# Relative-bias table replication moved from the sync queue to the scalar queue, and the first weight splits reordered against the first squares on the scalar and vector engines

A Trainium2 kernel in raw Bass, reviewed for correctness before it was run.

## The reference

~~~python
import math
import jax, jax.numpy as jnp
from jax import lax
import numpy as np
D_MODEL = 1024
BATCH = 1
SEQ = 512
DEPTH = 4
CHUNK = 64
N_META = 16
N_MIXERS = 3
N_POOL_LAYERS = (DEPTH + 2) // 3
N_DIFF_LAYERS = (DEPTH + 1) // 3
N_CONV_LAYERS = DEPTH // 3
POOL_WINDOWS = (2, 4, 8, 16)
POOL_GROUP = D_MODEL // len(POOL_WINDOWS)
DA_HEADS = 8
DA_HEAD_DIM = D_MODEL // (2 * DA_HEADS)
Q_BLOCK = 128
REL_BUCKETS = 32
REL_MAX_DIST = 128
CONV_WIDTH = 31
FFN_HIDDEN = ((8 * D_MODEL + 3 * 256 - 1) // (3 * 256)) * 256
RMS_EPS = 1e-6
LN_EPS = 1e-5
SUBLN_EPS = 1e-5
kernel_name = 'hybrid_pool_diffattn_conformer_trunk'
def rmsnorm(x, g, eps=RMS_EPS):
    xf = x.astype(jnp.float32)
    y = xf * lax.rsqrt(jnp.mean(xf * xf, axis=-1, keepdims=True) + eps)
    return (y * g.astype(jnp.float32)).astype(x.dtype)
def layernorm(x, g, b, eps=LN_EPS):
    xf = x.astype(jnp.float32)
    mu = jnp.mean(xf, axis=-1, keepdims=True)
    var = jnp.mean(jnp.square(xf - mu), axis=-1, keepdims=True)
    y = (xf - mu) * lax.rsqrt(var + eps)
    return (y * g.astype(jnp.float32) + b.astype(jnp.float32)).astype(x.dtype)
def chunk_id(pos):
    return jnp.where(pos < N_META, 0, 1 + (pos - N_META) // CHUNK)
def t5_bucket(rel):
    half = REL_BUCKETS // 2
    max_exact = half // 2
    offset = jnp.where(rel > 0, half, 0)
    n = jnp.abs(rel)
    log_ratio = jnp.log(jnp.maximum(n, 1).astype(jnp.float32) / max_exact) / math.log(REL_MAX_DIST / max_exact)
    large = jnp.minimum(max_exact + (log_ratio * (half - max_exact)).astype(jnp.int32), half - 1)
    return offset + jnp.where(n < max_exact, n, large)
def trailing_mean(xg, win):
    L = xg.shape[1]
    cs0 = jnp.pad(jnp.cumsum(xg.astype(jnp.float32), axis=1), ((0, 0), (1, 0), (0, 0)))
    lagged = jnp.pad(cs0, ((0, 0), (win, 0), (0, 0)))[:, 1:L + 1]
    count = jnp.minimum(jnp.arange(1, L + 1), win).astype(jnp.float32)[None, :, None]
    return (cs0[:, 1:] - lagged) / count
def pool_mixer(h, w, b, scale):
    B_, L, _ = h.shape
    groups = []
    for g, win in enumerate(POOL_WINDOWS):
        hg = h[..., g * POOL_GROUP:(g + 1) * POOL_GROUP]
        groups.append(trailing_mean(hg, win).astype(h.dtype) - hg)
    pooled = jnp.stack(groups, axis=2)
    mixed = jnp.einsum('blgc,gcd->blgd', pooled, w).reshape(B_, L, D_MODEL)
    return (mixed + b) * scale
def diff_attention(h, w_qkv, w_o, lq1, lk1, lq2, lk2, subln_g, rel_bias_table, lam_init):
    B_, L, _ = h.shape
    q, k, v = jnp.split(h @ w_qkv, 3, axis=-1)
    Lp = -(-L // Q_BLOCK) * Q_BLOCK
    pad = ((0, 0), (0, Lp - L), (0, 0))
    q = jnp.pad(q, pad).reshape(B_, Lp, DA_HEADS, 2, DA_HEAD_DIM)
    k = jnp.pad(k, pad).reshape(B_, Lp, DA_HEADS, 2, DA_HEAD_DIM)
    v = jnp.pad(v, pad).reshape(B_, Lp, DA_HEADS, 2 * DA_HEAD_DIM)
    f32 = jnp.float32
    lam = (jnp.exp(jnp.sum(lq1.astype(f32) * lk1.astype(f32)))
           - jnp.exp(jnp.sum(lq2.astype(f32) * lk2.astype(f32))) + lam_init)
    key_pos = jnp.arange(Lp, dtype=jnp.int32)
    key_chunk = chunk_id(key_pos)
    n_blk = Lp // Q_BLOCK
    qb = q.reshape(B_, n_blk, Q_BLOCK, DA_HEADS, 2, DA_HEAD_DIM).transpose(1, 0, 2, 3, 4, 5)
    scale = DA_HEAD_DIM ** -0.5
    def one_block(args):
        qi, blk = args
        q_pos = blk * Q_BLOCK + jnp.arange(Q_BLOCK, dtype=jnp.int32)
        s = jnp.einsum('bqhcd,bkhcd->bhcqk', qi, k).astype(f32) * scale
        bias = rel_bias_table.astype(f32)[t5_bucket(key_pos[None, :] - q_pos[:, None])]
        s = s + bias.transpose(2, 0, 1)[None, :, None]
        mask = key_chunk[None, :] <= chunk_id(q_pos)[:, None]
        p = jax.nn.softmax(jnp.where(mask, s, -jnp.inf), axis=-1)
        wts = p[:, :, 0] - lam * p[:, :, 1]
        return jnp.einsum('bhqk,bkhe->bqhe', wts.astype(v.dtype), v)
    o = lax.map(one_block, (qb, jnp.arange(n_blk, dtype=jnp.int32)))
    o = o.transpose(1, 0, 2, 3, 4).reshape(B_, Lp, DA_HEADS, 2 * DA_HEAD_DIM)[:, :L]
    o = rmsnorm(o, subln_g, SUBLN_EPS) * (1.0 - lam_init)
    return o.reshape(B_, L, D_MODEL) @ w_o
def conformer_conv(h, w_in, b_in, dw_w, dw_b, ln_g, ln_b, w_out, b_out):
    a, gate = jnp.split(h @ w_in + b_in, 2, axis=-1)
    u = a * jax.nn.sigmoid(gate)
    u = jnp.pad(u, ((0, 0), (CONV_WIDTH - 1, 0), (0, 0)))
    u = lax.conv_general_dilated(u, dw_w[:, None, :], window_strides=(1,), padding='VALID',
                                 dimension_numbers=('NWC', 'WIO', 'NWC'),
                                 feature_group_count=D_MODEL) + dw_b
    u = jax.nn.silu(layernorm(u, ln_g, ln_b))
    return u @ w_out + b_out
def swiglu_ffn(h, w_gate, w_up, w_down):
    return (jax.nn.silu(h @ w_gate) * (h @ w_up)) @ w_down
def _normal(k, shape, scale):
    return jax.random.normal(k, shape, jnp.float32) * scale
def setup_inputs(seed: int = 0) -> dict:
    key = jax.random.key(seed)
    ks = jax.random.split(key, 32)
    D, F = D_MODEL, FFN_HIDDEN
    return {
        'x': _normal(ks[0], (BATCH, SEQ, D), 1.0),
        'meta_tokens': _normal(ks[1], (N_META, D), 1.0),
        'norm_mix_g': 1.0 + _normal(ks[2], (DEPTH, D), 0.05),
        'norm_ffn_g': 1.0 + _normal(ks[3], (DEPTH, D), 0.05),
        'final_norm_g': 1.0 + _normal(ks[4], (D,), 0.05),
        'rel_bias_table': _normal(ks[5], (REL_BUCKETS, DA_HEADS), 0.5),
        'pool_w': _normal(ks[6], (N_POOL_LAYERS, len(POOL_WINDOWS), POOL_GROUP, POOL_GROUP), POOL_GROUP ** -0.5),
        'pool_b': _normal(ks[7], (N_POOL_LAYERS, D), 0.02),
        'pool_scale': 0.5 + _normal(ks[8], (N_POOL_LAYERS, D), 0.05),
        'attn_w_qkv': _normal(ks[9], (N_DIFF_LAYERS, D, 3 * D), D ** -0.5),
        'attn_w_o': _normal(ks[10], (N_DIFF_LAYERS, D, D), D ** -0.5),
        'attn_lambda_q1': _normal(ks[11], (N_DIFF_LAYERS, DA_HEAD_DIM), 0.1),
        'attn_lambda_k1': _normal(ks[12], (N_DIFF_LAYERS, DA_HEAD_DIM), 0.1),
        'attn_lambda_q2': _normal(ks[13], (N_DIFF_LAYERS, DA_HEAD_DIM), 0.1),
        'attn_lambda_k2': _normal(ks[14], (N_DIFF_LAYERS, DA_HEAD_DIM), 0.1),
        'attn_subln_g': 1.0 + _normal(ks[15], (N_DIFF_LAYERS, 2 * DA_HEAD_DIM), 0.05),
        'conv_w_in': _normal(ks[16], (N_CONV_LAYERS, D, 2 * D), D ** -0.5),
        'conv_b_in': _normal(ks[17], (N_CONV_LAYERS, 2 * D), 0.02),
        'conv_dw_w': _normal(ks[18], (N_CONV_LAYERS, CONV_WIDTH, D), CONV_WIDTH ** -0.5),
        'conv_dw_b': _normal(ks[19], (N_CONV_LAYERS, D), 0.02),
        'conv_ln_g': 1.0 + _normal(ks[20], (N_CONV_LAYERS, D), 0.05),
        'conv_ln_b': _normal(ks[21], (N_CONV_LAYERS, D), 0.02),
        'conv_w_out': _normal(ks[22], (N_CONV_LAYERS, D, D), D ** -0.5),
        'conv_b_out': _normal(ks[23], (N_CONV_LAYERS, D), 0.02),
        'ffn_w_gate': _normal(ks[24], (DEPTH, D, F), D ** -0.5),
        'ffn_w_up': _normal(ks[25], (DEPTH, D, F), D ** -0.5),
        'ffn_w_down': _normal(ks[26], (DEPTH, F, D), F ** -0.5),
    }
def reference(x, meta_tokens, norm_mix_g, norm_ffn_g, final_norm_g, rel_bias_table,
              pool_w, pool_b, pool_scale,
              attn_w_qkv, attn_w_o, attn_lambda_q1, attn_lambda_k1, attn_lambda_q2, attn_lambda_k2, attn_subln_g,
              conv_w_in, conv_b_in, conv_dw_w, conv_dw_b, conv_ln_g, conv_ln_b, conv_w_out, conv_b_out,
              ffn_w_gate, ffn_w_up, ffn_w_down):
    B_ = x.shape[0]
    meta = jnp.broadcast_to(meta_tokens[None].astype(x.dtype), (B_, N_META, D_MODEL))
    h = jnp.concatenate([meta, x], axis=1)
    for i in range(DEPTH):
        mixer, j = i % N_MIXERS, i // N_MIXERS
        y = rmsnorm(h, norm_mix_g[i])
        if mixer == 0:
            y = pool_mixer(y, pool_w[j], pool_b[j], pool_scale[j])
        elif mixer == 1:
            lam_init = 0.8 - 0.6 * math.exp(-0.3 * i)
            y = diff_attention(y, attn_w_qkv[j], attn_w_o[j], attn_lambda_q1[j], attn_lambda_k1[j],
                               attn_lambda_q2[j], attn_lambda_k2[j], attn_subln_g[j], rel_bias_table, lam_init)
        else:
            y = conformer_conv(y, conv_w_in[j], conv_b_in[j], conv_dw_w[j], conv_dw_b[j],
                               conv_ln_g[j], conv_ln_b[j], conv_w_out[j], conv_b_out[j])
        h = h + y
        h = h + swiglu_ffn(rmsnorm(h, norm_ffn_g[i]), ffn_w_gate[i], ffn_w_up[i], ffn_w_down[i])
    return rmsnorm(h[:, N_META:], final_norm_g)
_drawn_inputs = setup_inputs
def setup_inputs(seed=0):
    import zlib
    import numpy as np
    out = dict(_drawn_inputs(seed))
    spreads = {}
    factors = {'conv_b_in': 6.062, 'conv_dw_b': 3.624, 'conv_ln_b': 6.416, 'conv_b_out': 4.35}
    for name, (base, spread) in spreads.items():
        noise = np.random.default_rng([zlib.crc32(name.encode()), seed]).standard_normal(out[name].shape)
        drawn = base * np.exp(spread * noise) if base else spread * noise
        out[name] = __import__('jax').numpy.asarray(drawn.astype(out[name].dtype))
    for name, factor in factors.items():
        out[name] = (out[name] * factor).astype(out[name].dtype)
    return out
~~~

## The kernel before

This version passed the check below.

Parts that the change does not touch are left out, as marked.

~~~python
import math
from contextlib import ExitStack
import numpy as np
import concourse.bass as bass
from concourse import mybir
F32 = mybir.dt.float32
F32R = mybir.dt.float32r
I32 = mybir.dt.int32
ALU = mybir.AluOpType
ACT = mybir.ActivationFunctionType
ds = bass.ds
P = 128
D = 1024
SEQ = 512
META = 16
TOK = META + SEQ
HALF = TOK // 2
NB = D // P
PAIRS = NB // 2
NF = 2816 // P
HEADS = 8
HEAD_DIM = 64
BUCKETS = 32
MAX_DIST = 128
CHUNK = 64
TAPS = 31
TENSOR_TAPS = 13
UPAD = TAPS - 1
WINDOWS = (2, 4, 8, 16)
PADW = META + TOK
QT = SEQ // P
RMS_EPS, LN_EPS, SUBLN_EPS = 1e-6, 1e-5, 1e-5
LAM_INIT = 0.8 - 0.6 * math.exp(-0.3 * 1)
SLOT = 1024
SLOTS = 4
DOWN_SPLIT = (6, 6, 5, 5)
MASKED = -1e30
LOWEST = -3e38
RSQRT_SEED = 0x5F3759DF
REL0 = -(TOK - 1)
REL_N = P - REL0
REL_PITCH = 656
# ... lines 43 to 45 left out
ROWS = 64
(R_POOL0, R_FFN0, R_ATTN, R_FFN1, R_CONV, R_LN, R_FFN2, R_POOL3, R_FFN3, R_FINAL) = range(10)
SUMS_OF_PAIRS = (R_POOL0, R_LN)
SUMS_OF_SQUARES = (R_FFN0, R_FFN3)
(H_IN, H_POOL0, H_FFN0, H_ATTN, H_FFN1, H_CONV, H_FFN2, H_POOL3, H_FFN3) = range(9)
(Y_POOL0, Y_FFN0, Y_ATTN, Y_FFN1, Y_CONV, Y_FFN2, Y_POOL3, Y_FFN3) = range(8)
POOL_ORDER = (3, 0, 1, 2)
def t5_bucket(rel):
    half, exact = BUCKETS // 2, BUCKETS // 4
    n = abs(rel)
    if n >= exact:
        ratio = np.log(np.float32(n) / np.float32(exact)) / np.float32(math.log(MAX_DIST / exact))
        n = min(exact + int(np.float32(ratio * np.float32(half - exact))), half - 1)
    return n + (half if rel > 0 else 0)
def bucket_runs():
    runs = []
# ... lines 62 to 68 left out
def plan():
    cols, first = [], {}
    def phase(name, sizes):
        first[name] = len(cols)
        cols.extend(sizes)
        assert len(cols) % SLOTS == 0
    for layer in range(4):
        if layer in (0, 3):
# ... lines 77 to 84 left out
        phase(f"down{layer}", [n * P for n in DOWN_SPLIT] * NB)
    return cols, first
class Placer:
    def __init__(self, nc, offset, end):
# ... lines 89 to 94 left out
class Memory:
    def __init__(self, nc, ctx):
# ... lines 97 to 99 left out
        ctx.enter_context(nc.sbuf_tensor("arena", [P, words], F32))
# ... lines 101 to 130 left out
        self.table = new("table", [HEADS, BUCKETS])
        self.rel = new("rel", [HEADS, REL_PITCH])
        self.x_square = new("x_square", [P, NB * TOK])
        self.pool_z = new("pool_z", [P, 2, PADW])
        self.pool_s0 = new("pool_s0", [P, 2, PADW])
# ... lines 136 to 205 left out
class Semaphores:
    def __init__(self, sem):
# ... lines 208 to 210 left out
        self.table_in = sem("table_in")
        self.rel_out = sem("rel_out")
        self.bias_in = sem("bias_in")
        self.gain_in = sem("gain_in")
# ... lines 215 to 217 left out
        self.consts_ready = sem("consts_ready")
        self.rel_ready = sem("rel_ready")
        self.rows_turned = sem("rows_turned")
        self.lam_sums = sem("lam_sums")
# ... lines 222 to 224 left out
        self.tile_used = sem("tile_used")
        self.h_ready = sem("h_ready")
        self.sumsq_ready = sem("sumsq_ready")
        self.token_sums = sem("token_sums")
# ... lines 229 to 294 left out
def trunk(nc, a, out):
    cols, first = plan()
    tiles = len(cols)
    ctx = ExitStack()
    with ctx:
        m = Memory(nc, ctx)
        s = Semaphores(lambda name: ctx.enter_context(nc.semaphore(name)))
        raw_in = [ctx.enter_context(nc.semaphore(f"raw_in{i}")) for i in range(SLOTS)]
        ps = ctx.enter_context(nc.psum_tensor("ps", [P, 8, 512], F32))
        rel_dram = nc.dram_tensor("rel_scratch", [HEADS, P, REL_PITCH], F32, kind="Internal").ap()
# ... lines 305 to 310 left out
        def banks(b, half):
            return ps[:, b, 0:SEQ] if half == SEQ else ps[:, b:b + 2, 0:half]
        block = ctx.enter_context(nc.Block())
        @block.sync
        def _(sp):
            for i in range(QT):
                sp.dma_start(m.x_rows[:, i, :], a["x"][0, i * P:(i + 1) * P, :]).then_inc(s.x_in, 16)
            sp.dma_start(m.meta_rows[:, :], a["meta_tokens"]).then_inc(s.x_in, 16)
            sp.wait_ge(s.vec_zeroed, 1)
            for row, name in ((ROW_MIX, "norm_mix_g"), (ROW_FFN, "norm_ffn_g"), (ROW_POOL_B, "pool_b"),
                              (ROW_POOL_S, "pool_scale"), (ROW_DWB, "conv_dw_b"), (ROW_LNG, "conv_ln_g"),
                              (ROW_LNB, "conv_ln_b"), (ROW_CONV_OUT, "conv_b_out")):
                n = a[name].shape[0]
                sp.dma_start(m.vec_rows[row:row + n, :], a[name]).then_inc(s.vec_in, 16)
            sp.dma_start(m.vec_rows[ROW_CONV_IN:ROW_CONV_IN + 2, :],
                         a["conv_b_in"].rearrange("o (r n) -> (o r) n", r=2)).then_inc(s.vec_in, 16)
            sp.dma_start(m.vec_rows[ROW_DW:ROW_DW + TAPS, :], a["conv_dw_w"][0]).then_inc(s.vec_in, 16)
            sp.dma_start(m.vec_rows[ROW_SUBLN:ROW_SUBLN + 1, 0:P], a["attn_subln_g"]).then_inc(s.vec_in, 16)
            def load(off, i, per, src, at_col, width):
                slot = off % SLOTS
                sp.dma_start(m.w_raw[:, slot, at_col:at_col + width].rearrange("p (k c) -> p k c", k=src.shape[1]),
                             src).then_inc(raw_in[slot], 16)
            def free(off, i, per):
                if off >= SLOTS:
                    sp.wait_ge(s.lo_ready, off + i * per - SLOTS + 1)
            def columns(w, rows0, n_rows, c):
                return w[rows0:rows0 + n_rows, ds(c, P)].rearrange("(k p) c -> p k c", p=P)
            def load_pool(name, j):
                for n, g in enumerate(POOL_ORDER):
                    free(first[name] + n, 0, 0)
                    load(first[name] + n, 0, 0, a["pool_w"][j, g].rearrange("(k p) c -> p k c", p=P), 0, 512)
            def load_pairs(name, w0, w1, n):
                t0 = first[name]
                with sp.Fori(0, n // 2) as i:
                    for c in range(4):
                        free(t0 + c, i, 4)
                        load(t0 + c, i, 4, columns((w0, w1)[c % 2], 0, D, i * (2 * P) + (c // 2) * P), 0, SLOT)
            def load_out(name, w, split, per_round):
                t0 = first[name]
                per = per_round * len(split)
                with sp.Fori(0, NB // per_round) as i:
                    for c in range(per):
                        k0, n = sum(split[:c % len(split)]), split[c % len(split)]
                        free(t0 + c, i, per)
                        load(t0 + c, i, per, columns(w, k0 * P, n * P, i * (per_round * P) + (c // len(split)) * P),
                             0, n * P)
            def load_ffn(layer):
                load_pairs(f"up{layer}", a["ffn_w_gate"][layer], a["ffn_w_up"][layer], NF)
                load_out(f"down{layer}", a["ffn_w_down"][layer], DOWN_SPLIT, 2)
            load_pool("pool0", 0)
            for n, name in enumerate(("attn_lambda_q1", "attn_lambda_k1", "attn_lambda_q2", "attn_lambda_k2")):
                sp.dma_start(m.lam_rows[:, n, :], a[name].to_broadcast([P, HEAD_DIM])).then_inc(s.lam_in, 16)
            with nc.allow_non_contiguous_dma(reason="256 values, once"):
                sp.dma_start(m.table[:, :], a["rel_bias_table"].rearrange("b h -> h b")).then_inc(s.table_in, 16)
            sp.wait_ge(s.rel_ready, 1)
            sp.dma_start(rel_dram, m.rel[:, :].rearrange("h (o n) -> h o n", o=1).to_broadcast([HEADS, P, REL_PITCH]))\
                .then_inc(s.rel_out, 16)
            sp.wait_ge(s.rel_out, 16)
            load_ffn(0)
            t0 = first["attn"]
            w = a["attn_w_qkv"][0]
            with sp.Fori(0, HEADS) as i:
                for c, (k0, n, c0) in enumerate(((0, 8, 0), (0, 8, D), (0, 4, 2 * D), (4, 4, 2 * D))):
                    free(t0 + c, i, 4)
                    load(t0 + c, i, 4, columns(w, k0 * P, n * P, i * P + c0), 0, n * P)
            load_out("attn_out", a["attn_w_o"][0], (8,), 4)
            load_ffn(1)
            w = a["conv_w_in"][0]
            load_pairs("conv_in", w[:, 0:D], w[:, D:2 * D], NB)
            load_out("conv_out", a["conv_w_out"][0], (8,), 4)
            load_ffn(2)
            load_pool("pool3", 1)
            load_ffn(3)
            sp.wait_ge(s.tile_used, tiles)
            sp.dma_start(m.gain_rows[:, :], a["final_norm_g"].rearrange("(o n) -> o n", o=1).to_broadcast([P, D]))\
                .then_inc(s.gain_in, 16)
            for i in range(QT):
                sp.wait_ge(s.out_ready, i + 1)
                sp.dma_start(out[0, i * P:(i + 1) * P, :], m.out_rows[:, i, :]).then_inc(s.out_done, 16)
            sp.wait_ge(s.out_done, 16 * QT)
        @block.gpsimd
        def _(pool):
            pool.memset(m.vec_rows[:, :], 0.0).then_inc(s.vec_zeroed, 1)
            pool.memset(m.ident[:, :], 0.0)
            pool.memset(m.ones[:, :], 1.0)
            for t in range(META):
                pool.memset(m.inv_count[:, t:t + 1], 1.0 / (t + 1))
            padded = (m.pool_z, m.pool_s0, m.pool_s1, m.wide_z, m.wide_s0, m.wide_s1)
            for t in padded:
                pool.memset(t[:, :, 0:META], 0.0)
            pool.drain()
            pool.affine_select(out=m.ident[:, :], in_=m.ident[:, :], compare_op=ALU.not_equal, fill=1.0, base=0,
                               pattern=[[-1, P]], channel_multiplier=1).then_inc(s.consts_ready, 1)
            def sum_squares(r, hn):
                wait(pool, s.token_sums, r)
                wait(pool, s.rstd_sums, r)
                pool.memset(m.sumsq[:, :], 0.0)
                pool.drain()
                with pool.Fori(0, NB) as d:
                    if r in SUMS_OF_SQUARES:
                        pool.wait_ge(s.square_ready, d + (squares_before(r) + 1))
                        square = blk(m.x_square, d)
                    else:
                        pool.wait_ge(s.h_ready, d + (NB * hn + 1))
                        pool.tensor_tensor(m.square[:, :], blk(m.h, d), blk(m.h, d), ALU.mult)
                        pool.drain()
                        square = m.square[:, :]
                    pool.tensor_tensor(m.sumsq[:, :], m.sumsq[:, :], square, ALU.add).then_inc(s.sumsq_ready, 1)
                    pool.drain()
            def sum_windows(which):
                pool.wait_ge(s.pool_read, 4 * which + 1)
                src = m.wide_z
# ... lines 423 to 431 left out
            pool.wait_ge(s.table_in, 16)
            pool.memset(m.rel[:, REL_N:], 0.0)
            for i0, n, b in bucket_runs():
                last = pool.tensor_copy(m.rel[:, i0:i0 + n], m.table[:, b:b + 1].to_broadcast([HEADS, n]))
            pool.drain().then_inc(s.rel_ready, 1)
            sum_windows(0)
            sum_squares(R_FFN0, H_POOL0)
            sum_squares(R_ATTN, H_FFN0)
            pool.wait_ge(s.tile_used, first["attn"])
            pool.wait_ge(s.rel_out, 16)
            pool.dma_start(m.bias[:, :].rearrange("p (h n) -> p h n", h=HEADS),
                           bass.AP(rel_dram.tensor, -REL0 - BIAS0, [[REL_PITCH - 1, P], [P * REL_PITCH, HEADS], [1, TOK]]))\
                .then_inc(s.bias_in, 16)
            pool.memset(m.weights_meta[:, :], 0.0)
# ... lines 446 to 452 left out
            def scale_rows(hd):
# ... lines 454 to 466 left out
                pool.tensor_tensor(m.o_rows[:, :, :], m.o_rows[:, :, :],
                                   r.rearrange("p (j o) -> p j o", o=1).to_broadcast([P, 5, P]), ALU.mult)\
                    .then_inc(s.o_scaled, 1)
            with pool.Fori(1, HEADS) as hd:
# ... lines 471 to 493 left out
        def _(pe):
# ... lines 495 to 522 left out
            def pool_layer(name, which, r, yn, hn):
                pe.wait_ge(s.h_ready, NB * hn)
                if r in SUMS_OF_PAIRS:
                    sum_squares(r, m.x_square)
                else:
                    sum_tokens(r)
# ... lines 529 to 554 left out
            def pair_layer(name, n, e0, r, yn, hn, t0, half, conv=False):
# ... lines 556 to 568 left out
                def pairs(i, head, pars=range(2)):
                    for par in pars:
# ... lines 571 to 573 left out
                        elif head:
                            pe.wait_ge(s.h_ready, NB * hn + 7 + par)
                        else:
                            pe.wait_ge(s.pairs_read, i * 2 + (e0 + par - 1))
                        for c in range(2):
# ... lines 579 to 592 left out
                            if head and par == 0:
                                if c == 0:
                                    pe.wait_ge(s.h_ready, NB * (hn + 1))
                                    sum_tokens(r)
                                else:
# ... lines 598 to 609 left out
            def out_layer(name, hn, x_hi, x_lo, split, per_round, ready, ready0, entry, t0=0, half=HALF):
                tile0 = first[name]
                per = per_round * len(split)
                def round_of(i, head):
                    for g in range(per_round):
# ... lines 615 to 617 left out
                        else:
                            pe.wait_ge(s.h_ready, i * per_round + (NB * hn + g - 1))
                        k = 0
                        for c, n in enumerate(split):
# ... lines 622 to 638 left out
            def project(h, c, k0, k1):
                head = isinstance(h, int) and h == 0
                tile0 = first["attn"]
                if k0 == 0:
                    if head and c == 0:
                        pe.wait_ge(s.h_ready, NB * H_FFN0 + 7)
                    elif c == 2:
                        pe.wait_ge(s.qkv_read, h * 3 + 1)
# ... lines 647 to 700 left out
            def attn_out(g, k):
                tile = first["attn_out"] + g
                if k == 0:
# ... lines 704 to 710 left out
                    elif g >= 4:
                        pe.wait_ge(s.h_ready, NB * H_ATTN + g - 3)
                pe.wait_ge(s.turned_lo, turn_number(k + 2, "o") + 1)
                mm = chunk(2 * (g % 4), HALF, tile % SLOTS, k * P, operand(m.o_hi, k, 0, HALF),
# ... lines 715 to 717 left out
            def attention_step(h, proj, mid, old):
# ... lines 719 to 739 left out
                if proj:
                    project(h, 0, 4, 8)
                    if isinstance(h, int) and h == 0:
                        pe.wait_ge(s.h_ready, NB * (H_FFN0 + 1))
                        sum_tokens(R_ATTN)
                if old:
# ... lines 746 to 804 left out
            for d in range(NB):
                wait(pe, s.h_ready, d - 5)
                for i in range(QT):
                    mm = pe.transpose(ps[:, d % 6, i * P:(i + 1) * P], m.x_rows[:, i, d * P:(d + 1) * P],
# ... lines 809 to 842 left out
            ffn(3, R_FFN3, Y_FFN3, H_POOL3, META, SEQ)
            pe.wait_ge(s.h_ready, NB * (H_FFN3 + 1))
            for i in range(QT):
                if i == 3:
# ... lines 847 to 854 left out
        def ahead(name, n_groups, per_group, rounds):
            t0 = first[name]
            def tiles_of(last, g):
                shift = (rounds - 1) * (n_groups // rounds) * per_group if last else 0
                base = t0 + 2 + g * per_group
                return [(base + c, cols[base + c + shift] if base + c + shift < tiles else 0)
                        for c in range(per_group)]
            return tiles_of
        @block.scalar
        def _(act):
# ... lines 865 to 872 left out
            def y_hi(d, hn, yn, row, t0, n):
                act.wait_ge(s.h_ready, d + (NB * hn + 1))
                act.activation(blk(m.y_hi, d, t0, n), blk(m.h, d, t0, n), ACT.Copy, scale=vec_col(row, d))\
                   .then_inc(s.y_hi_ready, 1)
            def squares(ready, ready0, src, square):
                for d in range(NB):
                    act.wait_ge(ready, ready0 + d + 1)
# ... lines 880 to 893 left out
            def pool_layer(name, hn, yn, row):
                tile0 = first[name]
                for c in (2, 3):
                    split_hi(tile0 + c, 0, 0, cols[tile0 + c])
                if name == "pool0":
                    act.wait_ge(s.vec_ready, 1)
                    for d in range(NB):
                        y_hi(d, H_IN, Y_POOL0, ROW_MIX + 0, 0, TOK)
                for g in range(4):
                    for d in (2 * g, 2 * g + 1):
                        y_hi(d, hn, yn, row, 0, TOK)
                        act.activation(blk(m.x_square, d), blk(m.h, d), ACT.Square).then_inc(s.square_ready, 1)
                    if g < 2:
                        split_hi(tile0 + 4 + g, 0, 0, cols[tile0 + 4 + g])
            def ffn(layer, hn, yn, row, t0=0, n=TOK):
                f0 = NF * layer
# ... lines 910 to 930 left out
                act.activation(m.wtm_hi[:, j0:last, :],
                               ps[0:META, 6, 0:(last - j0) * P].rearrange("p (j e) -> p j e", e=P), ACT.Copy)\
                   .then_inc(s.turned_hi, 1)
            def attention_step(h, proj, mid, old):
                h1, h2 = h - 1, h - 2
                t0 = first["attn"]
                if mid:
                    wait(act, s.scores_done, h1 * 5)
                    for c, (hi, x) in enumerate(((m.q_hi, m.q), (m.k_hi, m.k))):
                        act.wait_ge(s.qkv_read, h1 * 3 + (c + 1))
                        act.activation(hi[:, :], x[:, :], ACT.Copy).then_inc(s.qk_hi_ready, 1)
                if old:
                    weights_hi(h, "w3", 3, 3)
                if proj:
                    split_hi(t0 + 2, h, 4, 512)
                if mid:
                    exponentials(h1, 0)
                if old:
                    act.wait_ge(s.pv_done, h2 + 1)
                    act.wait_ge(s.row_scales, h2 + 1)
                    for j in range(QT + 1):
                        e = act.activation(m.o_rows[:, j, :], ps[:, 4 + j // QT, (j % QT) * P:(j % QT + 1) * P],
                                           ACT.Copy, scale=m.row_scale[:, j:j + 1])
                    e.then_inc(s.o_copied, 1)
                    act.wait_ge(s.o_copied, h2 + 1)
                    for j in range(QT + 1):
                        e = act.activation(m.o_sq[:, j, :], m.o_rows[:, j, :], ACT.Square,
                                           accum_out=m.o_ss[:, j:j + 1])
                    e.then_inc(s.o_squares, 1)
                if mid:
                    act.wait_ge(s.turned, turn_number(h, "v") + 1)
                    act.activation(m.v_hi[:, 1:, :], ps[:, 7, :].rearrange("p (j e) -> p j e", j=QT), ACT.Copy)
                    act.activation(m.v_hi[0:META, 0, :], ps[0:META, 6, 0:P], ACT.Copy).then_inc(s.turned_hi, 1)
                if proj:
                    split_hi(t0 + 3, h, 4, 512)
                if mid:
                    exponentials(h1, 1)
                if proj:
                    split_hi(t0 + 4, h, 4, SLOT)
                if old:
                    act.wait_ge(s.turned, turn_number(h, "o") + 1)
                    act.activation(blk(m.o_hi, h2, META, SEQ), ps[:, 7, :], ACT.Copy, scale=m.sub_gain[:, 0:1])
                    act.activation(blk(m.o_hi, h2, 0, META), ps[:, 6, 0:META], ACT.Copy, scale=m.sub_gain[:, 0:1])\
                       .then_inc(s.turned_hi, 1)
                if mid:
                    exponentials(h1, 2)
                if mid:
                    weights_hi(h, "w01", 0, 1)
                if proj:
                    split_hi(t0 + 5, h, 4, SLOT)
                if mid:
                    exponentials(h1, 3)
                    exponentials(h1, 4)
                    weights_hi(h, "w2", 2, 2)
            for t in range(2):
                split_hi(t, 0, 0, cols[t])
            squares(s.h_ready, 0, m.h, m.x_square)
            pool_layer("pool0", H_POOL0, Y_FFN0, ROW_FFN + 0)
            act.wait_ge(s.lam_sums, 1)
            act.activation(m.lam_s[:, 2:4], m.lam_s[:, 0:2], ACT.Exp).then_inc(s.lam_exps, 1)
            ffn(0, H_FFN0, Y_ATTN, ROW_MIX + 1)
            attention_step(0, True, False, False)
            attention_step(1, True, True, False)
            with act.Fori(2, HEADS) as h:
                attention_step(h, True, True, True)
            attention_step(HEADS, False, True, True)
            attention_step(HEADS + 1, False, False, True)
            rounds("attn_out", NB, 1, 2, lambda d: y_hi(d, H_ATTN, Y_FFN1, ROW_FFN + 1, 0, TOK))
            ffn(1, H_FFN1, Y_CONV, ROW_MIX + 2)
            def conv_gate(c):
                act.wait_ge(s.pairs_read, c + (2 * NF + 1))
                act.activation(m.cv_sig[:, :], m.cv_gate[:, :], ACT.Sigmoid, bias=vec_col(ROW_CONV_IN + 1, c))\
                   .then_inc(s.sig_ready, 1)
                par = conv_parity[0] % 2
                conv_parity[0] += 1
                act.wait_ge(s.u_ready, c + 1)
                wait(act, s.conv_done, c - 1)
                act.activation(m.u_hi[:, par, :], m.cv_u[:, :], ACT.Copy).then_inc(s.u_hi_ready, 1)
                for tap in range(TENSOR_TAPS):
                    for dst, w in ((m.tap_hi, m.vec_hi), (m.tap_lo, m.vec_lo)):
                        e = act.activation(dst[:, par, tap, :], m.ident[:, :], ACT.Copy,
                                           scale=w[:, ds(c * ROWS + (ROW_DW + tap), 1)].bitcast(F32))
                e.then_inc(s.taps_ready, 1)
            conv_parity = [0]
            act.wait_ge(s.tile_used, first["conv_in"])
            act.activation(m.vec_hi[:, :], m.vec[:, :], ACT.Copy).then_inc(s.vec_hi_ready, 1)
            act.wait_ge(s.vec_lo_ready, 1)
            rounds("conv_in", NB, 2, NB // 2, conv_gate, True)
            squares(s.cv_centred, 0, m.cv, m.cv_square)
            for c in range(NB):
                act.wait_ge(s.cv_scaled, c + 1)
                act.activation(blk(m.cv, c), blk(m.cv, c), ACT.Silu, scale=vec_col(ROW_LNG, c),
                               bias=vec_col(ROW_LNB, c)).then_inc(s.cv_silu_ready, 1)
                act.wait_ge(s.cv_silu_ready, c + 1)
                act.activation(blk(m.cv_hi, c), blk(m.cv, c), ACT.Copy).then_inc(s.cv_hi_ready, 1)
            rounds("conv_out", NB, 1, 2, lambda d: y_hi(d, H_CONV, Y_FFN2, ROW_FFN + 2, 0, TOK))
            ffn(2, H_FFN2, Y_POOL3, ROW_MIX + 3)
            pool_layer("pool3", H_POOL3, Y_FFN3, ROW_FFN + 3)
            ffn(3, None, None, None, META, SEQ)
        @block.vector
        def _(dve):
            def split_lo(t, i, per, n):
                if n == 0:
                    return
                slot = t % SLOTS
                dve.wait_ge(s.hi_ready, i * per + (t + 1))
                dve.tensor_tensor(m.w_lo[:, slot, 0:n], m.w_raw[:, slot, 0:n],
                                  m.w_hi[:, slot, 0:n].bitcast(F32), ALU.subtract).then_inc(s.lo_ready, 1)
            def y_lo(d, yn, row, t0, n):
                dve.wait_ge(s.y_hi_ready, d + (NB * yn + 1))
                dve.scalar_tensor_tensor(out=blk(m.y_lo, d, t0, n), in0=blk(m.h, d, t0, n), scalar=vec_col(row, d),
                                         in1=blk(m.y_hi, d, t0, n).bitcast(F32), op0=ALU.mult, op1=ALU.subtract)\
                   .then_inc(s.y_ready, 1)
            def rsqrt(x, r, n):
                t = m.tok_t[:, 0:n]
# ... lines 1046 to 1083 left out
            def rounds(name, groups, per_group, n_rounds, epilogue, before=None):
                tiles_of = ahead(name, groups, per_group, n_rounds)
                per_round = groups // n_rounds
                def one(i, last, head=False):
                    for g in range(per_round):
                        for t, n in tiles_of(last, g):
                            split_lo(t, i, per_round * per_group, n)
                        if head and g == 0 and before:
                            before()
# ... lines 1093 to 1100 left out
            def pool_layer(name, which, r, yn, row):
# ... lines 1102 to 1119 left out
                def residual(g, z, sums):
# ... lines 1121 to 1131 left out
                    for b in range(2):
                        d = 2 * g + b
                        dve.scalar_tensor_tensor(out=blk(m.h, d), in0=m.pooled[:, b, :],
                                                 scalar=m.pool_bs[:, which, d:d + 1], in1=blk(m.h, d),
                                                 op0=ALU.add, op1=ALU.add).then_inc(s.h_ready, 1)
                for c in (2, 3):
                    split_lo(tile0 + c, 0, 0, cols[tile0 + c])
                if name == "pool0":
                    for d in range(NB):
# ... lines 1141 to 1143 left out
                for n in range(1, 4):
# ... lines 1145 to 1147 left out
                    if g > 0:
                        for d in (2 * g - 2, 2 * g - 1):
                            y_lo(d, yn, row, 0, TOK)
                        split_lo(tile0 + 3 + g, 0, 0, cols[tile0 + 3 + g])
                    residual(g, m.pool_z, sums)
                dve.wait_ge(s.wide_summed, which + 1)
# ... lines 1154 to 1156 left out
            def out_rounds(name, per_group, n_rounds, half, t0, bank_bias, yn, row, sets=(0, 4)):
                def add(d):
# ... lines 1159 to 1165 left out
                    else:
                        e = dve.scalar_tensor_tensor(out=hd, in0=banks(base, half), scalar=vec_col(bank_bias, d),
                                                     in1=hd, op0=ALU.add, op1=ALU.add)
                    e.then_inc(s.h_ready, 1)
                    if row is not None:
                        y_lo(d, yn, row, 0, TOK)
# ... lines 1172 to 1249 left out
            def attention_step(h, proj, mid, old):
# ... lines 1251 to 1261 left out
                if proj:
                    split_lo(t0 + 2, h, 4, 512)
                if mid:
                    combine(h1, 0)
                if proj:
                    if isinstance(h, int) and h == 0:
                        rstd_of(R_ATTN, RMS_EPS)
                    dve.drain()
                    read_projection(h, 0, m.q, HEAD_DIM ** -0.5)
                if old:
                    dve.wait_ge(s.o_squares, h2 + 1)
                    dve.tensor_scalar(m.o_x[:, :], m.o_ss[:, 0:5], 1.0 / P, SUBLN_EPS, ALU.mult, ALU.add)
                    dve.drain()
                    dve.tensor_scalar(m.o_i[:, :], m.o_x[:, :].bitcast(I32), 1, None, ALU.logical_shift_right)
                    dve.drain()
                    dve.tensor_scalar(m.o_r[:, :].bitcast(I32), m.o_i[:, :], -1, RSQRT_SEED, ALU.mult, ALU.add)\
                       .then_inc(s.o_guessed, 1)
                if mid:
                    dve.wait_ge(s.turned_hi, turn_number(h, "v") + 1)
                    dve.tensor_tensor(m.v_lo[:, 1:, :], ps[:, 7, :].rearrange("p (j e) -> p j e", j=QT),
                                      m.v_hi[:, 1:, :].bitcast(F32), ALU.subtract)
                    dve.tensor_tensor(m.v_lo[0:META, 0, :], ps[0:META, 6, 0:P], m.v_hi[0:META, 0, :].bitcast(F32),
                                      ALU.subtract).then_inc(s.turned_lo, 1)
                    row_maxima(h1, 1)
                if proj:
                    split_lo(t0 + 3, h, 4, 512)
                if mid:
                    combine(h1, 1)
                    row_maxima(h1, 2)
                if old:
                    dve.wait_ge(s.turned_hi, turn_number(h, "o") + 1)
                    dve.scalar_tensor_tensor(out=blk(m.o_lo, h2, META, SEQ), in0=ps[:, 7, :],
                                             scalar=m.sub_gain[:, 0:1], in1=blk(m.o_hi, h2, META, SEQ).bitcast(F32),
                                             op0=ALU.mult, op1=ALU.subtract)
                    dve.scalar_tensor_tensor(out=blk(m.o_lo, h2, 0, META), in0=ps[:, 6, 0:META],
                                             scalar=m.sub_gain[:, 0:1], in1=blk(m.o_hi, h2, 0, META).bitcast(F32),
                                             op0=ALU.mult, op1=ALU.subtract).then_inc(s.turned_lo, 1)
                if proj:
                    split_lo(t0 + 4, h, 4, SLOT)
                    read_projection(h, 1, m.k, 1.0)
                if mid:
                    weights_lo(h, "w01", 0, 1)
                    combine(h1, 2)
                    row_maxima(h1, 3)
                if proj:
                    split_lo(t0 + 5, h, 4, SLOT)
                if mid:
                    combine(h1, 3)
                if proj:
                    read_projection(h, 2, m.v, 1.0)
                if mid:
                    row_maxima(h1, 4)
                    combine(h1, 4)
                    weights_lo(h, "w2", 2, 2)
            for t in range(2):
                split_lo(t, 0, 0, cols[t])
            dve.wait_ge(s.rows_turned, 1)
            dve.tensor_copy(m.h[:, :].rearrange("p (d n) -> p d n", d=NB)[:, :, 0:META],
                            ps[:, 6, 0:NB * META].rearrange("p (d n) -> p d n", d=NB))
            for d in range(NB):
                dve.wait_ge(s.rows_turned, d + 2)
                dve.tensor_copy(blk(m.h, d, META, SEQ), ps[:, d % 6, :]).then_inc(s.h_ready, 1)
                if d >= 3 and d % 2 == 1:
                    add_squares(R_POOL0, d // 2 - 1, m.x_square)
            add_squares(R_POOL0, PAIRS - 1, m.x_square)
            dve.wait_ge(s.rows_turned, NB + 2)
            dve.tensor_copy(m.vec[:, :], ps[:, 7, :]).then_inc(s.vec_ready, 1)
            dve.drain()
            by_block = m.vec[:, :].rearrange("p (d r) -> p r d", d=NB)
            dve.tensor_tensor(m.pool_bs[:, :, :], by_block[:, ROW_POOL_B:ROW_POOL_B + 2, :],
                              by_block[:, ROW_POOL_S:ROW_POOL_S + 2, :], ALU.mult)
            dve.wait_ge(s.lam_in, 16 * 4)
            for n in range(2):
                dve.drain()
                e = dve.tensor_tensor_reduce(out=m.lam_prod[:, :], in0=m.lam_rows[:, 2 * n, :],
                                             in1=m.lam_rows[:, 2 * n + 1, :], scale=1.0, scalar=0.0, op0=ALU.mult,
                                             op1=ALU.add, accum_out=m.lam_s[:, n:n + 1])
            e.then_inc(s.lam_sums, 1)
            dve.tensor_scalar(m.sub_gain[:, :], vec_col(ROW_SUBLN, 0), 1.0 - LAM_INIT, None, ALU.mult)
            pool_layer("pool0", 0, R_POOL0, Y_FFN0, ROW_FFN + 0)
            dve.wait_ge(s.lam_exps, 1)
            dve.scalar_tensor_tensor(out=m.neg_lam[:, :], in0=m.lam_s[:, 3:4], scalar=-LAM_INIT,
                                     in1=m.lam_s[:, 2:3], op0=ALU.add, op1=ALU.subtract)
            ffn(0, R_FFN0, Y_ATTN, ROW_MIX + 1)
            attention_step(0, True, False, False)
            attention_step(1, True, True, False)
            with dve.Fori(2, HEADS) as h:
                attention_step(h, True, True, True)
            attention_step(HEADS, False, True, True)
            attention_step(HEADS + 1, False, False, True)
            out_rounds("attn_out", 1, 2, HALF, 0, None, Y_FFN1, ROW_FFN + 1, (0, 2, 4, 6))
            ffn(1, R_FFN1, Y_CONV, ROW_MIX + 2)
            conv_parity = [0]
            dve.wait_ge(s.vec_hi_ready, 1)
            dve.tensor_tensor(m.vec_lo[:, :], m.vec[:, :], m.vec_hi[:, :].bitcast(F32), ALU.subtract)\
               .then_inc(s.vec_lo_ready, 1)
            def add_products(c, par):
                dve.wait_ge(s.conv_done, c + 1)
                dve.tensor_tensor(halves(blk(m.cv, c)), banks(4 * par + 2, HALF), halves(blk(m.cv, c)), ALU.add)\
                   .then_inc(s.cv_ready, 1)
            def conv_block(c):
                par = conv_parity[0] % 2
                base = 4 * par
                conv_parity[0] += 1
                r2 = halves(m.rstd[:, :])
                dve.wait_ge(s.tile_used, c * 2 + (first["conv_in"] + 2))
                dve.tensor_tensor(halves(m.cv_gate[:, :]), banks(base + 2, HALF), r2, ALU.mult)\
                   .then_inc(s.pairs_read, 1)
                dve.tensor_tensor(halves(m.cv_a[:, :]), banks(base, HALF), r2, ALU.mult)
                dve.drain()
                dve.wait_ge(s.sig_ready, c + 1)
                dve.scalar_tensor_tensor(out=m.cv_u[:, UPAD:], in0=m.cv_a[:, :], scalar=vec_col(ROW_CONV_IN, c),
                                         in1=m.cv_sig[:, :], op0=ALU.add, op1=ALU.mult).then_inc(s.u_ready, 1)
                dve.drain()
                sums = (blk(m.cv, c), m.cv_odd[:, :])
                for n, tap in enumerate(range(TENSOR_TAPS, TAPS)):
                    u = m.cv_u[:, tap:tap + TOK]
                    if n == 0:
                        dve.tensor_scalar(sums[0], u, vec_col(ROW_DW + tap, c), vec_col(ROW_DWB, c), ALU.mult, ALU.add)
                    elif n == 1:
# ... lines 1382 to 1430 left out
INPUTS = """x meta_tokens norm_mix_g norm_ffn_g final_norm_g rel_bias_table pool_w pool_b pool_scale
# ... lines 1432 to 1434 left out
def kernel(**inputs):
# ... lines 1436 to 1439 left out
    for name in INPUTS:
        arrays[f"in_{name}"] = np.ascontiguousarray(inputs[name])
        a[name] = nc.dram_tensor(f"in_{name}", arrays[f"in_{name}"].shape, F32, kind="ExternalInput").ap()
    out = nc.dram_tensor("out_rows_dram", (1, SEQ, D), F32, kind="ExternalOutput").ap()
# ... lines 1444 to 1447 left out
~~~

## The change

The sync engine should stream weights without stopping for the relative-bias row. The scalar engine therefore issues the copy of `m.rel` into `rel_dram` once the first pooling layer and the lambda exponentials are done, and Pool still waits on `rel_out` before it gathers the bias. The scalar and vector engines also handle the squares of the first residual before splitting weight tiles 0 and 1, so these squares do not wait for weight DMAs.

~~~diff
--- before.py
+++ after.py
@@ -361,12 +361,8 @@
             for n, name in enumerate(("attn_lambda_q1", "attn_lambda_k1", "attn_lambda_q2", "attn_lambda_k2")):
                 sp.dma_start(m.lam_rows[:, n, :], a[name].to_broadcast([P, HEAD_DIM])).then_inc(s.lam_in, 16)
             with nc.allow_non_contiguous_dma(reason="256 values, once"):
                 sp.dma_start(m.table[:, :], a["rel_bias_table"].rearrange("b h -> h b")).then_inc(s.table_in, 16)
-            sp.wait_ge(s.rel_ready, 1)
-            sp.dma_start(rel_dram, m.rel[:, :].rearrange("h (o n) -> h o n", o=1).to_broadcast([HEADS, P, REL_PITCH]))\
-                .then_inc(s.rel_out, 16)
-            sp.wait_ge(s.rel_out, 16)
             load_ffn(0)
             t0 = first["attn"]
             w = a["attn_w_qkv"][0]
             with sp.Fori(0, HEADS) as i:
@@ -981,14 +977,17 @@
                 if mid:
                     exponentials(h1, 3)
                     exponentials(h1, 4)
                     weights_hi(h, "w2", 2, 2)
+            squares(s.h_ready, 0, m.h, m.x_square)
             for t in range(2):
                 split_hi(t, 0, 0, cols[t])
-            squares(s.h_ready, 0, m.h, m.x_square)
             pool_layer("pool0", H_POOL0, Y_FFN0, ROW_FFN + 0)
             act.wait_ge(s.lam_sums, 1)
             act.activation(m.lam_s[:, 2:4], m.lam_s[:, 0:2], ACT.Exp).then_inc(s.lam_exps, 1)
+            act.wait_ge(s.rel_ready, 1)
+            act.dma_start(rel_dram, m.rel[:, :].rearrange("h (o n) -> h o n", o=1).to_broadcast([HEADS, P, REL_PITCH]))\
+                .then_inc(s.rel_out, 16)
             ffn(0, H_FFN0, Y_ATTN, ROW_MIX + 1)
             attention_step(0, True, False, False)
             attention_step(1, True, True, False)
             with act.Fori(2, HEADS) as h:
@@ -1312,10 +1311,8 @@
                 if mid:
                     row_maxima(h1, 4)
                     combine(h1, 4)
                     weights_lo(h, "w2", 2, 2)
-            for t in range(2):
-                split_lo(t, 0, 0, cols[t])
             dve.wait_ge(s.rows_turned, 1)
             dve.tensor_copy(m.h[:, :].rearrange("p (d n) -> p d n", d=NB)[:, :, 0:META],
                             ps[:, 6, 0:NB * META].rearrange("p (d n) -> p d n", d=NB))
             for d in range(NB):
@@ -1323,8 +1320,10 @@
                 dve.tensor_copy(blk(m.h, d, META, SEQ), ps[:, d % 6, :]).then_inc(s.h_ready, 1)
                 if d >= 3 and d % 2 == 1:
                     add_squares(R_POOL0, d // 2 - 1, m.x_square)
             add_squares(R_POOL0, PAIRS - 1, m.x_square)
+            for t in range(2):
+                split_lo(t, 0, 0, cols[t])
             dve.wait_ge(s.rows_turned, NB + 2)
             dve.tensor_copy(m.vec[:, :], ps[:, 7, :]).then_inc(s.vec_ready, 1)
             dve.drain()
             by_block = m.vec[:, :].rearrange("p (d r) -> p r d", d=NB)
~~~

## The check

The check is the build for the chip, then a run in the instruction-level simulator with its race detector on. The run must end, and the outputs must be finite and agree with the reference within bounds. The ways it can end:

A. it passes
B. a data race: two accesses to the same memory (SBUF, PSUM or DRAM) that nothing orders, a PSUM bank conflict among them
C. a semaphore race: a wait that different increments can meet, or an increment or clear that is not ordered with a wait and can change what the wait sees
D. deadlock or hang: instructions wait on each other for ever, whether the build finds the cycle, the simulator stops, or the run times out
E. NaN or inf turns up in an output or on the way
F. wrong values: finite, but they differ from the reference by more than the check allows
G. a read of memory that was never written or still holds another tile's data, or an access out of bounds
H. the build refuses the kernel: no space, an operand or instruction that the hardware rules do not allow, or a check of the builder such as low-precision accumulation
I. the chip stops the program with an error

## The review, before the run

**Lifetime of `m.rel`: the riskiest point.** Pool writes `m.rel`, and `pool.drain().then_inc(s.rel_ready, 1)` publishes it. The new `act.wait_ge(s.rel_ready, 1)` orders the DMA's read after that write.

What matters is who writes those bytes next. Before, SP ran `sp.wait_ge(s.rel_out, 16)` ahead of `load_ffn(0)`. Every FFN0 weight tile, and so every FFN0 result, came after the end of the read. After the change, the only visible wait on `rel_out` is Pool's, behind `pool.wait_ge(s.tile_used, first["attn"])`, when all of FFN0's tiles have been used. ACT goes straight from `dma_start` into `ffn(0, ...)`. A DMA is asynchronous, so issue order on ACT does not order its read against later writes by ACT or DVE.

**Do FFN0's buffers share the bytes?** The `Memory` lines are mostly left out, so this is worked out from sizes, in fp32 words per partition:
- `h`, `y_hi`, `y_lo`: 3 × 4224 = 12672.
- `w_raw`, `w_hi`, `w_lo`: 3 × 4096 = 12288.
- FFN hidden, hi and lo, 22 × 528 each: 23232.
- Total: 48192.

The Trainium skill's SBUF page gives about 208 KiB usable per partition, which is 53248 words. About 5000 remain.

`x_square` alone takes 4224 and the six padded pool buffers about 6500. `x_rows` takes 4096 more, besides `vec` and the token rows. The pooling-phase buffers must therefore lie over the FFN's hidden area. `m.rel` comes from the same `new(...)` run, between `table` and `x_square`. The `bias` DMA waiting for all of FFN0's tiles fits the same overlay.

`x_square` survives this because FFN0 results need the rstd, which needs every square. `m.rel` has no such chain once SP's wait is gone.

The read is also long. It replicates 8 × 128 × 656 × 4 bytes, about 2.7 MB, from eight partitions. That is over ten microseconds, while FFN0's first tiles are already loaded. An ACT or DVE write of hidden data is then unordered with the DMA's read.

**`rel_dram` and `bias`.** One DMA raises `rel_out` by 16 and Pool waits for 16 before its gather. Safe.

**Deadlock on `rel_ready`.** Pool needs only `table_in`, which SP issues without waiting on ACT. Pool reaches `rel_ready` before `sum_windows(0)`, which pooling layer 0 needs anyway. No cycle.

**Reordered squares and splits.** ACT's `squares` needs `h_ready` 1 to 8. DVE raises it after PE transposes of `x_rows`, which need no weights. DVE's `add_squares` needs `square_ready` from those same squares. DVE then waits for `hi_ready` 1 and 2, which ACT raises next. Both engines keep tile order 0, 1, 2, 3, so the `hi_ready` and `lo_ready` counts are unchanged. No cycle.

**SP running ahead.** `up0` starts at tile 4, and `free` waits for `lo_ready` ≥ 1 there. The slot's raw data is released only after both splits. `raw_in` still has one DMA in flight per slot.

**`x_square` reuse.** ACT's second set of squares still follows `h_ready` from the residual, which needs the first norm. Unchanged.

**Build and numerics.** A plain fp32 copy from the ACT queue is a legal hardware-generated DMA, with the same access pattern as before. Its 1024 rows over eight engines stay far below the descriptor limit. No arithmetic changes.

**Least trusted place:** `act.dma_start(rel_dram, ...)` followed directly by `ffn(0, ...)`, with no `rel_out` wait before the FFN writes. The open point is the exact placement of `m.rel`.

Chances: A 0.21, B 0.71, C 0.01, D 0.02, E 0.01, F 0.02, G 0.01, H 0.01, I 0.00.

Forecast: B

## The result

The version failed with a data race.

~~~text
RaceCondition: Single-core race (core 0)
WRITE(hid_hi_85) without proper synchronization with prior op READ(rel_76) that updates rel_out to 16, but this WRITE only waited on rel_out >= 0. The prior op is SDMA packets on HWDGE queue of Activation (qActDynamicHW) engines 0,1,2,3,4,5,6,7 (#0 on engine 0).
Prior Instruction I-7874 : ACT DMACopy wait:S[rel_ready]>=1 out=[dt.float32@rel_scratch_set:[[656, 1024], [1, 1], [1, 656]]] in=[dt.float32@rel_76_set:[[656, 8], [0, 128], [1, 656]]] queue=qActDynamicHW mode=Copy oob_is_err=True cce_op=AluOpType.bypass single_packet=False ant_dge_precooked=False  update:S[rel_out]+=16
Current Instruction I-7909 : ACT Activation out=[dt.float32r@hid_hi_85_set:R[Activation_tmp_7907][[11616, 128], [1, 528]]] in=[dt.float32@hid_90_set:[[528, 128], [1, 528]], 0, 1, 0] func=ActivationFunctionType.Copy  update:S[hid_hi_ready]++1
~~~

## The repair

A later version passed the same check. Against the failing version:

~~~diff
--- before.py
+++ after.py
@@ -203,18 +203,19 @@
         new = Placer(nc, y_at, end)
         self.out_rows = new("out_rows", [P, QT, D])
         self.gain_rows = new("gain_rows", [P, D])
 class Semaphores:
     def __init__(self, sem):
         self.x_in = sem("x_in")
         self.vec_in = sem("vec_in")
         self.lam_in = sem("lam_in")
         self.table_in = sem("table_in")
+        self.rel_once_out = sem("rel_once_out")
         self.rel_out = sem("rel_out")
         self.bias_in = sem("bias_in")
         self.gain_in = sem("gain_in")
         self.out_done = sem("out_done")
         self.vec_zeroed = sem("vec_zeroed")
         self.vec_ready = sem("vec_ready")
         self.consts_ready = sem("consts_ready")
         self.rel_ready = sem("rel_ready")
         self.rows_turned = sem("rows_turned")
@@ -295,18 +296,19 @@
 def trunk(nc, a, out):
     cols, first = plan()
     tiles = len(cols)
     ctx = ExitStack()
     with ctx:
         m = Memory(nc, ctx)
         s = Semaphores(lambda name: ctx.enter_context(nc.semaphore(name)))
         raw_in = [ctx.enter_context(nc.semaphore(f"raw_in{i}")) for i in range(SLOTS)]
         ps = ctx.enter_context(nc.psum_tensor("ps", [P, 8, 512], F32))
+        rel_once = nc.dram_tensor("rel_once", [HEADS, REL_PITCH], F32, kind="Internal").ap()
         rel_dram = nc.dram_tensor("rel_scratch", [HEADS, P, REL_PITCH], F32, kind="Internal").ap()
         def vec_col(row, block):
             return m.vec[:, ds(block * ROWS + row, 1)]
         def blk(t, d, t0=0, n=TOK):
             return t[:, ds(d * TOK + t0, n)]
         def halves(ap, half=HALF):
             return ap if half == SEQ else ap.rearrange("p (b n) -> p b n", b=2)
         def banks(b, half):
             return ps[:, b, 0:SEQ] if half == SEQ else ps[:, b:b + 2, 0:half]
@@ -975,23 +977,25 @@
                 if proj:
                     split_hi(t0 + 5, h, 4, SLOT)
                 if mid:
                     exponentials(h1, 3)
                     exponentials(h1, 4)
                     weights_hi(h, "w2", 2, 2)
             squares(s.h_ready, 0, m.h, m.x_square)
             for t in range(2):
                 split_hi(t, 0, 0, cols[t])
+            act.wait_ge(s.rel_ready, 1)
+            act.dma_start(rel_once, m.rel[:, :]).then_inc(s.rel_once_out, 16)
             pool_layer("pool0", H_POOL0, Y_FFN0, ROW_FFN + 0)
             act.wait_ge(s.lam_sums, 1)
             act.activation(m.lam_s[:, 2:4], m.lam_s[:, 0:2], ACT.Exp).then_inc(s.lam_exps, 1)
-            act.wait_ge(s.rel_ready, 1)
-            act.dma_start(rel_dram, m.rel[:, :].rearrange("h (o n) -> h o n", o=1).to_broadcast([HEADS, P, REL_PITCH]))\
+            act.wait_ge(s.rel_once_out, 16)
+            act.dma_start(rel_dram, rel_once.rearrange("h (o n) -> h o n", o=1).to_broadcast([HEADS, P, REL_PITCH]))\
                 .then_inc(s.rel_out, 16)
             ffn(0, H_FFN0, Y_ATTN, ROW_MIX + 1)
             attention_step(0, True, False, False)
             attention_step(1, True, True, False)
             with act.Fori(2, HEADS) as h:
                 attention_step(h, True, True, True)
             attention_step(HEADS, False, True, True)
             attention_step(HEADS + 1, False, False, True)
             rounds("attn_out", NB, 1, 2, lambda d: y_hi(d, H_ATTN, Y_FFN1, ROW_FFN + 1, 0, TOK))
~~~

## Which parts matter

Each of these was run through the same check:

- only the part of the repair at lines 212 to 212 (from `self.rel_out = sem("rel_out")`) of the failing version: failed with a data race, as before
- only the part of the repair at lines 304 to 304 (from `rel_dram = nc.dram_tensor("rel_scratch", [HEADS, P, REL_PITCH], F32, k`) of the failing version: failed with a data race, as before
- the repair without its part at lines 984 to 984 (from `pool_layer("pool0", H_POOL0, Y_FFN0, ROW_FFN + 0)`) of the failing version: deadlocked ("DeadlockException: Deadlock detected! / simulate(): machine quiescent with 44 timeline(s) still parked — deadlock: /   core 0 I-12264: parked on SemWait { wait: SyncWait { sync_type: semaphore, id: 117, ant_name: Some("lo_ready"), wait_mode: sem_ge_reg, wait_value: None, wait_reg: Some("SP_tmp_192") }, receive_overhead_ns: 0 }")
- the repair without its part at lines 987 to 988 (from `act.wait_ge(s.rel_ready, 1)`) of the failing version: failed with a data race, as before

## Why

**The fault.** The change moves the read of `m.rel` to ACT and drops the wait that protected its bytes. ACT now issues `act.dma_start(rel_dram, m.rel[:, :]...)` with `.then_inc(s.rel_out, 16)`, and the next line is `ffn(0, H_FFN0, Y_ATTN, ROW_MIX + 1)`. The DMA runs on after its issue, so ACT's program order does not hold back ACT's own later writes.

The tool names the two sides. The prior operation is the DMA's `READ(rel_76)`. The current one is an ACT Copy from `hid_90` that does `WRITE(hid_hi_85)`, whose only wait on the DMA's semaphore was `rel_out >= 0`, which is no wait. The report means that these two tensors share bytes. `hid_hi` has a row pitch of 11616 words, which is 22 × 528, the whole hidden activation.

**Why the version before passed.** SP ran `sp.wait_ge(s.rel_out, 16)` before `load_ffn(0)`. FFN0's results need FFN0's weights, so every write of `hid_hi` followed the end of the read. In the failing version the only printed wait on `rel_out` is Pool's, after `pool.wait_ge(s.tile_used, first["attn"])`. That protects the gather of `m.bias`, far too late for `hid_hi`.

**The repair.** It splits the copy in two.
- Before `pool_layer("pool0", ...)`, ACT waits for `rel_ready` and copies `m.rel` once into a DRAM tensor, `rel_once`. That is 8 × 656 × 4 = 20,992 bytes, against 2,686,976 for the replicated read.
- After the pooling layer and the exponentials, `act.wait_ge(s.rel_once_out, 16)` proves that the SBUF read is over.
- The replication then reads `rel_once`, which nothing printed writes again. It may overlap FFN0 freely.

This is a cure. A completion wait now stands between the read of `m.rel` and ACT's write of `hid_hi`, and the long DMA no longer touches SBUF.

**What the part runs decide.**
- The semaphore alone, or the DRAM tensor alone, fails as before. They are only declarations.
- Without the lines at 987 to 988, the early copy exists but the late DMA still reads `m.rel`. It races as before.
- Without the part at 984, the wait on `rel_once_out` stays but nothing increments it, and the run deadlocks. In code order, ACT splits tiles 0 to 5, then reaches that wait, then `ffn(0)`, which would split more. SP's `up0` loop starts at tile 4. In trip i = 1, c = 2, `free` needs `lo_ready` ≥ 6 + 4 − 4 + 1 = 7. By this count SP waits for DVE, which waits for `hi_ready` from ACT, which waits for an increment that does not exist. The message shows only SP's park on `lo_ready`; the rest is read from the code.

Within this repair, the early copy and the part that holds both the wait and the new source are therefore needed together, with the declarations they use. The wait and the new source were not run apart from each other.

**What has nothing to do with it.** The reordered `squares` and splits on ACT and DVE stay in the passing version. The removal of SP's wait, which did open the race, stays too: SP need not stall once ACT has its own wait.

**What is not settled.** The line that makes `rel` is printed, but the start of its placer and the lines that place `hid_hi` are left out, so the extent of the overlap is not shown. The message reports one pair of accesses, so whether other FFN0 writes also met the read is not shown. A smaller repair, `act.wait_ge(s.rel_out, 16)` just before `ffn(0, ...)`, would order the reported pair, at the price of stalling ACT for the whole replication (not run).

## On a chip

It could do harm on a chip: DMA and engines run side by side, and the Trainium skill's page "DMA: Bandwidth & Descriptors" gives the completion semaphore as the ordering a kernel author has. An early `hid_hi` write could put FFN values into the replicated bias rows, and so finite but wrong attention scores. Whether the write ever catches the read in real timing is shown by nothing here.

## The review in hindsight

The review named the fault, the DMA's read, a write of hidden data by ACT or DVE, and the letter. The step that decided it was asking "who writes those bytes next" and seeing that the deleted SP wait had also guarded reuse of the memory: "A DMA is asynchronous, so issue order on ACT does not order its read against later writes by ACT or DVE."

The size count made an overlay on the hidden area likely without the placement lines, and the tool's `hid_hi_85` bears it out.

One inference is looser than it sounds. The sum shows that the pooling-phase buffers as a group cannot fit beside the FFN buffers. It does not place `m.rel` itself. The review bridges this with the order of the `new(...)` lines and says at the end that the exact placement is open, so the forecast was fairly hedged.

The closing of the other suspicions also held: the reordered squares and splits, the `rel_ready` chain (with ACT's wait moved earlier) and SP running ahead are all in the version that passed.

## What to carry to other kernels

When a DMA moves to another queue and a completion wait is deleted with it, list everything that wait ordered. Besides the consumer of the destination, it may have kept the source's bytes from being reused. Where buffers overlay one another, look for each engine's next write of the source's bytes and a completion wait on its path; program order on the issuing engine does not serve. If that wait would be long, a short copy out of SBUF can free the bytes early, as in the repair here; its completion must then be proved, as by a wait on its own semaphore, both before an engine's compute writes those bytes again and before the copy is read.
